# A change to a kernel

A Trainium2 kernel in Tile. Each change is traced through the code before it is run; then its result is given, and at the end why.

## The inputs

From the reference program:

~~~python
D_MODEL = 1024
BATCH = 1
SEQ = 256
DEPTH = 1
DEC_BATCH = 1
DEC_SEQ = 2048
PAST_LEN = 128
GRID_W = 64
WIN_ROWS = 8
WIN_COLS = 16
NA_HEADS = 8
NA_HEAD_DIM = D_MODEL // 16
NA_WIDTH = NA_HEADS * NA_HEAD_DIM
F_GROUPS = 8
F_GROUP_DIM = D_MODEL // 16
F_WIDTH = F_GROUPS * F_GROUP_DIM
MIX_WIDTH = NA_WIDTH + F_WIDTH
IN_WIDTH = 4 * NA_WIDTH + 2 * F_WIDTH
Q_BLOCK_COLS = 16
N_COL_BLOCKS = GRID_W // Q_BLOCK_COLS
K_SLAB_COLS = 2 * Q_BLOCK_COLS
RMS_EPS = 1e-6
NEG_INF = -1e30
kernel_name = 'hybrid_na_fourier_encoder'
_drawn_inputs = setup_inputs
def setup_inputs(seed: int = 0) -> dict:
    key = jax.random.key(seed)
    ks = jax.random.split(key, 12)
    f32 = jnp.float32
    nrm = lambda k, shp: jax.random.normal(k, shp, f32)
    return {
        'x_prompt': nrm(ks[0], (BATCH, SEQ, D_MODEL)),
        'x_sample': nrm(ks[1], (DEC_BATCH, DEC_SEQ, D_MODEL)),
        'w_in': nrm(ks[2], (DEPTH, D_MODEL, IN_WIDTH)) * D_MODEL ** -0.5,
        'rpb': nrm(ks[3], (DEPTH, NA_HEADS, 2 * WIN_ROWS - 1, 2 * WIN_COLS - 1)) * 0.5,
        'w_fourier': nrm(ks[4], (DEPTH, F_WIDTH, F_WIDTH)) * F_WIDTH ** -0.5,
        'b_fourier': nrm(ks[5], (DEPTH, F_WIDTH)) * 0.01,
        'g_pre': 1.0 + 0.1 * nrm(ks[6], (DEPTH, D_MODEL)),
        'g_na': 1.0 + 0.1 * nrm(ks[7], (DEPTH, NA_WIDTH)),
        'g_f': 1.0 + 0.1 * nrm(ks[8], (DEPTH, F_WIDTH)),
        'w_out': nrm(ks[9], (DEPTH, MIX_WIDTH, D_MODEL)) * MIX_WIDTH ** -0.5,
        'g_post': 1.0 + 0.1 * nrm(ks[10], (DEPTH, D_MODEL)),
    }
def setup_inputs(seed=0):
    import zlib
    import numpy as np
    out = dict(_drawn_inputs(seed))
    spreads = {}
    factors = {'b_fourier': 7.811}
    for name, (base, spread) in spreads.items():
        noise = np.random.default_rng([zlib.crc32(name.encode()), seed]).standard_normal(out[name].shape)
        drawn = base * np.exp(spread * noise) if base else spread * noise
        out[name] = __import__('jax').numpy.asarray(drawn.astype(out[name].dtype))
    for name, factor in factors.items():
        out[name] = (out[name] * factor).astype(out[name].dtype)
    return out
~~~

## The kernel

This version passes the check below. Parts that the changes do not touch are left out, as marked.

~~~python
from collections import deque
from contextlib import ExitStack
import numpy as np
import concourse.bacc as bacc
import concourse.bass as bass
import concourse.tile as tile
from concourse import mybir
from concourse.bass_utils import run_bass_kernel_spmd
F32 = mybir.dt.float32
F32R = mybir.dt.float32r
I32 = mybir.dt.int32
AF = mybir.ActivationFunctionType
ALU = mybir.AluOpType
PSUM = bass.MemoryType.PSUM
DRAM = bass.MemoryType.DRAM
TP, TS = 256, 2048
T = TP + TS
D = 1024
KC = 8
NA = 512
EPS = 1e-6
# ... lines 22 to 27 stand in the diff
    n1 = np.arange(128)
    f1 = np.zeros((128, 128))
    for k1 in range(64):
        f1[:, 2 * k1] = np.cos(2 * np.pi * ((k1 * n1) % 128) / 128)
        f1[:, 2 * k1 + 1] = np.sin(2 * np.pi * ((k1 * n1) % 128) / 128) if k1 else (-1.0) ** n1
    c["f1"] = f1
    nrm = 1.0 / np.sqrt(2048 * 64)
    n2 = np.arange(16)
    d = np.zeros((128, 16, 128))
    for g in range(16):
        for kl in range(4):
            k1 = 4 * g + kl
            for k2 in range(16):
                if k1:
                    k = k1 + 128 * k2
                elif k2 < 8:
                    k = 128 * k2
                else:
                    k = 64 + 128 * (k2 - 8)
                co = np.cos(2 * np.pi * ((n2 * k) % 2048) / 2048) * nrm
                si = np.sin(2 * np.pi * ((n2 * k) % 2048) / 2048) * nrm
                ca = k2 * 4 + kl
                cb = 64 + ca
                r0 = (kl * 2) * 16 + n2
                r1 = (kl * 2 + 1) * 16 + n2
# ... lines 53 to 73 left out
    for b in range(2):
        s = slice(64 * b, 64 * b + 64)
# ... lines 76 to 79 left out
    for p in range(128):
        cc = 31 - p % 32
        for b in range(2):
            qc = 32 * b + cc
            ws = min(max(qc - 8, 0), 48)
            kc = 24 * b + np.arange(40)
            cm[p, b] = np.where((kc >= ws) & (kc < ws + 16), 0.0, BIG)
# ... lines 87 to 92 left out
    c["rmask"] = rm
    return {k: np.ascontiguousarray(v.astype(np.float32)) for k, v in c.items()}
def layout(inp):
    a = {}
    x = np.concatenate([inp["x_prompt"].reshape(TP, D), inp["x_sample"].reshape(TS, D)], 0)
    a["xn"] = x
    a["xt"] = x.reshape(18, 128, KC, 128).transpose(0, 3, 2, 1)
    w = inp["w_in"][0].reshape(KC, 128, 6, 512)
    q, k, v, za, u, zf = [w[:, :, i] for i in range(6)]
    a["wvu"] = np.stack([m[:, :, h * 256:(h + 1) * 256].reshape(2, 4, 128, 256).transpose(0, 2, 1, 3)
                         for m in (v, u) for h in range(2)])
    a["wz"] = np.stack([m[:, :, h * 128:(h + 1) * 128].transpose(1, 0, 2) for m in (zf, za, k, q) for h in range(4)])
# ... lines 105 to 110 left out
    a["bf"] = inp["b_fourier"][0].reshape(4, 128).T
    a["gpre"] = inp["g_pre"][0].reshape(KC, 128).T
    a["gmix"] = np.concatenate([inp["g_na"][0], inp["g_f"][0]]).reshape(8, 128).T
    a["wo"] = inp["w_out"][0].reshape(2, 4, 128, D)
    a["gpost"] = inp["g_post"][0].reshape(1, D)
    return {k: np.ascontiguousarray(v) for k, v in a.items()}
def pbc(ap, n=128):
    return bass.AP(tensor=ap.tensor, offset=ap.offset, ap=[[0, n]] + [list(d) for d in ap.ap[1:]])
def newton(nc, y, s, t):
    if y.shape[-1] == 1:
        nc.vector.scalar_tensor_tensor(out=t, in0=y, scalar=s, in1=y, op0=ALU.mult, op1=ALU.mult)
    else:
        nc.vector.tensor_tensor(out=t, in0=y, in1=y, op=ALU.mult)
        nc.vector.tensor_tensor(out=t, in0=t, in1=s, op=ALU.mult)
    nc.vector.tensor_scalar(t, t, -0.5, 1.5, ALU.mult, ALU.add)
def rsqrt_act(nc, pool, dst, ssum, n, scale):
    s = pool.tile([128, n], F32, tag="rs", name="rs")
    nc.vector.tensor_scalar(s, ssum, scale, EPS, ALU.mult, ALU.add)
    y = pool.tile([128, n], F32, tag="ry", name="ry")
    nc.scalar.activation(y, s, AF.Sqrt)
    nc.vector.reciprocal(y, y)
    t = pool.tile([128, n], F32, tag="rt", name="rt")
    newton(nc, y, s, t)
    nc.vector.tensor_tensor(out=dst, in0=y, in1=t, op=ALU.mult)
def rsqrt_dve(nc, pool, dst, ssum, n, scale):
    s = pool.tile([128, n], F32, tag="ds", name="ds")
    nc.vector.tensor_scalar(s, ssum, scale, EPS, ALU.mult, ALU.add)
    i = pool.tile([128, n], I32, tag="di", name="di")
    nc.vector.tensor_scalar(i, s.bitcast(I32), 1, None, ALU.logical_shift_right)
    nc.vector.tensor_scalar(i, i, -1, 0x5F3759DF, ALU.mult, ALU.add)
    y = i.bitcast(F32)
    t = pool.tile([128, n], F32, tag="dt", name="dt")
    for k in range(3):
        newton(nc, y, s, t)
        o = dst if k == 2 else pool.tile([128, n], F32, tag="dy%d" % k, name="dy")
        nc.vector.tensor_tensor(out=o, in0=y, in1=t, op=ALU.mult)
        y = o
def mm3(nc, out, lh, ll, rh, rl, first, last):
    nc.tensor.matmul(out, lh, rh, start=first, stop=False)
    nc.tensor.matmul(out, lh, rl, start=False, stop=False)
    nc.tensor.matmul(out, ll, rh, start=False, stop=last)
def build(tc, A, O):
    nc = tc.nc
    es = ExitStack()
    es.enter_context(tc.manual_schedule(engines={mybir.EngineType.PE}))
    cst = es.enter_context(tc.tile_pool(name="cst", bufs=1))
    dr = es.enter_context(tc.tile_pool(name="dr", bufs=1, space=DRAM))
# ... lines 158 to 160 left out
    zD = dr.tile([2, 512, T], F32, name="zD")
# ... lines 162 to 165 left out
    oD = dr.tile([T, D], F32, name="oD")
    yD = dr.tile([2, 4, 128, T], F32, name="yD")
    ident = cst.tile([128, 128], F32, name="ident")
# ... lines 169 to 172 left out
    gmix = cst.tile([128, KC], F32, name="gmix")
# ... lines 174 to 176 left out
    invf = cst.tile([128, 18], F32, name="invf")
    inva = cst.tile([128, 18], F32, name="inva")
    dnyq = cst.tile([128, 2], F32, name="dnyq")
    cm = cst.tile([128, 2, 40], F32, name="cm")
    rmask = cst.tile([128, 11], F32, name="rmask")
# ... lines 182 to 184 left out
    st = ph.enter_context(tc.tile_pool(name="st", bufs=2))
    hp = ph.enter_context(tc.tile_pool(name="hp", bufs=1))
    ps = ph.enter_context(tc.tile_pool(name="psA", bufs=5, space=PSUM))
# ... lines 188 to 196 left out
    def split(raw, shape, g, eng):
        eng.tensor_tensor(out=raw, in0=raw, in1=g.unsqueeze(2).to_broadcast(shape), op=ALU.mult)
        wh = gt(shape, F32R, "wh")
        nc.scalar.copy(wh, raw)
        wl = gt(shape, F32R, "wl")
        nc.vector.tensor_tensor(out=wl, in0=raw, in1=wh.bitcast(F32), op=ALU.subtract)
        return wh, wl
    WS = [128, 4, 256]
# ... lines 205 to 210 left out
    raws = [load(WS, A["wvu"][0, 0], "wr")]
# ... lines 212 to 216 left out
    for j in range(2):
        wh = gt(WS, F32R, "wh")
        wl = gt(WS, F32R, "wl")
        w.append((wh, wl))
    def split0(j):
        wh, wl = w[j]
# ... lines 223 to 228 left out
    def proj_tok(out, cols, w):
        for k in range(KC):
            wh, wl = w[k // 4]
# ... lines 232 to 244 left out
    for c in range(18):
# ... lines 246 to 256 left out
        sq = st.tile([128, 128], F32, tag="sq", name="sq")
# ... lines 258 to 260 left out
        if c == 16:
            raws = load_vu(1)
# ... lines 263 to 283 left out
    raws = load_vu(2)
# ... lines 285 to 294 left out
    for half in range(2):
        w = split_vu(raws, nc.gpsimd)
        if half == 0:
            raws = load_vu(3)
        hs = slice(half * 256, half * 256 + 256)
# ... lines 300 to 322 left out
    for b in range(16):
        kind, blk = divmod(b, 4)
        wh, wl = nw
# ... lines 326 to 328 left out
        for cs in CH:
# ... lines 330 to 342 left out
            if kind < 2:
                nc.scalar.activation(f[:, :n], f[:, :n], AF.Silu)
                nc.sync.dma_start(zD[kind, rows, cs], f[:, :n])
            else:
                dst = kD if kind == 2 else qD
                fh = st.tile([128, 512], F32R, tag="fh", name="fh", bufs=2)
                nc.scalar.copy(fh[:, :n], f[:, :n])
                nc.gpsimd.tensor_tensor(out=f[:, :n].bitcast(F32R), in0=f[:, :n], in1=fh[:, :n].bitcast(F32),
                                        op=ALU.subtract)
                for i, src in enumerate((fh[:, :n].bitcast(F32), f[:, :n])):
                    nc.sync.dma_start(dst[blk, i, :, :, cs].rearrange("d h t -> h d t"), src)
# ... lines 354 to 362 left out
    def load_d(j):
        return load([128, 8, 128], A["d2"][:, 8 * j:8 * j + 8, :], "d2")
    zgs = [load_z(0)]
    d2 = [load_d(0)]
    zgs.append(load_z(1))
    d2.append(load_d(1))
    ph.close()
    kp0 = es.enter_context(tc.tile_pool(name="kp0", bufs=1, side="right"))
    tp = es.enter_context(tc.tile_pool(name="tp", bufs=1, side="right"))
    jl = es.enter_context(tc.tile_pool(name="jl", bufs=3, side="right"))
    pq_ = ExitStack()
    sqp = pq_.enter_context(tc.tile_pool(name="sqp", bufs=1, side="right"))
    sqs = sqp.tile([128, T], F32, name="sqs")
    ab = pf.enter_context(tc.tile_pool(name="ab", bufs=1))
    ps = pf.enter_context(tc.tile_pool(name="psF", bufs=4, space=PSUM))
    pg = ExitStack()
    sm = pg.enter_context(tc.tile_pool(name="smF", bufs=1))
    f256 = sm.tile([128, 2, 258], F32, name="f256")
    nc.sync.dma_start(f256, A["f256"])
    up = sm.tile([128, 2, 512], F32, name="up")
    nc.sync.dma_start(up, uD.rearrange("(t p) c -> p t c", p=128))
    cs2 = sm.tile([128, 2, 128], F32, name="cs2")
    nc.sync.dma_start(cs2, A["cs"])
    wf = sm.tile([128, 4, 512], F32, name="wf")
    nc.sync.dma_start(wf, A["wf"])
    AB = []
    for c in range(4):
        th = ab.tile([128, 2, NCOL], F32R, name=f"abh{c}")
        tl = ab.tile([128, 2, NCOL], F32R, name=f"abl{c}")
        AB.append((th, tl))
    def split_ps(dh, dl, src):
        nc.scalar.copy(dh, src)
        nc.vector.tensor_tensor(out=dl, in0=src, in1=dh.bitcast(F32), op=ALU.subtract)
    def stage2(gq, zg, c):
        th, tl = AB[c]
        p = ps.tile([128, 4, 128], F32, tag="b", name="pab")
# ... lines 399 to 401 left out
        for m in range(2):
            src = p[:, :, m * 64:m * 64 + 64].rearrange("p g (k l) -> p g k l", l=4)
            v = lambda a: a[:, m, :1024].rearrange("p (k q g l) -> p q g k l", k=16, q=4, g=4)[:, gq]
            split_ps(v(th), v(tl), src)
        if gq == 0:
            p = ps.tile([128, 2], F32, tag="a", name="pny")
            nc.tensor.matmul(p, zg[0][:, c * 128:c * 128 + 128], dnyq, start=True, stop=True)
            split_ps(th[:, :, 1024:1025], tl[:, :, 1024:1025], p.unsqueeze(2))
        if gq == 2:
            p = ps.tile([128, 2, 129], F32, tag="a", name="pup")
# ... lines 412 to 416 left out
    def pq(m):
        th, tl = [], []
        for c in range(4):
# ... lines 420 to 422 left out
            p = ps.tile([128, 512], F32, tag="a", name="ppq")
            nc.tensor.matmul(p, cs2[:, m, :], wf[:, c, :], start=True, stop=True)
            split_ps(h[:, c % 2, :], l[:, c % 2, :], p)
            th.append(h[:, c % 2, :])
            tl.append(l[:, c % 2, :])
        PQ.append((th, tl))
    for gq in range(4):
        for c in range(4):
            stage2(gq, zgs[gq], c)
        if gq < 2:
            zgs.append(load_z(gq + 2))
# ... lines 434 to 437 left out
    def load_k(pool, pr, nq=4):
        kk, jobs = [], []
        n = 2 * T // nq
        for i in range(2):
            t = pool.tile([128, 2, T], F32R, tag="k%d" % i, name="kt")
            kk.append(t.rearrange("p h (r c) -> p h r c", c=64))
            for q in range(nq):
                src = kD[pr, i].rearrange("d h t -> d (h t)")[:, q * n:q * n + n]
                src = bass.AP(tensor=src.tensor, offset=src.offset, ap=[[0, 2]] + [list(x) for x in src.ap])
                dst = t.rearrange("p h t -> p (h t)")[:, q * n:q * n + n].bitcast(F32)
                jobs.append((dst, src))
        return kk, jobs
    def load_t(pr):
        tt = tp.tile([128, 2, 2, 480], F32, tag="tt", name="tt")
        jobs = []
        R = A["rp"]
        for b in range(2):
            for rr in range(4):
                src = bass.AP(tensor=R.tensor, offset=R.offset + (rr * 96 + pr * 24) * 79 + (8 if b == 0 else 0),
                              ap=[[1, 32], [79, 24], [1, 40]])
                jobs.append((tt[32 * rr:32 * rr + 32, b].rearrange("p h (i x) -> p (h i) x", x=40), src))
        return tt, jobs
    def mask_t(tt, b, h):
# ... lines 461 to 474 stand in the diff
            t = jl.tile([128, 2, 128], F32, tag="vm", name="vm", bufs=6)
            blk = key % 9
            nc.sync.dma_start(t, vD[:, 4 * blk:4 * blk + 4, :, pr * 128:pr * 128 + 128]
                              .rearrange("b r c e -> (r c) b e"))
            vmain[pr, key] = t
# ... lines 480 to 486 stand in the diff
                g = dict(k0=4, nr=8, t0=4, blks=[1, 2])
            elif rb == 8:
                g = dict(k0=28, nr=8, t0=0, blks=[7 + 9, 8 + 9])
            else:
                g = dict(k0=4 * rb - 4, nr=11, t0=0, blks=[rb - 1, rb, rb + 1])
            g["rb"] = rb
            g["pr"] = pr
            for b in range(2):
                for h in range(2):
                    units.append((g, b, h))
        return units
    def prep(g):
        rb, pr = g["rb"], g["pr"]
        cs = slice(pr * 128, pr * 128 + 128)
        ts = slice(rb * 256, rb * 256 + 256)
        q = jl.tile([128, 2, 256], F32R, tag="q", name="q", bufs=3)
        nc.sync.dma_start(q.bitcast(F32), qD[pr, :, :, :, ts].rearrange("i d h t -> (i d) h t"))
        g["q"] = q
        g["v"] = [get_v(pr, x) for x in g["blks"]]
        ve = jl.tile([88, 2, 128], F32, tag="ve", name="ve", bufs=3)
        for b in range(2):
            c0 = 0 if b == 0 else 24
            nc.sync.dma_start(ve[:8 * g["nr"], b, :], vD[1 - b, g["k0"]:g["k0"] + g["nr"], c0:c0 + 8, cs])
        g["ve"] = ve
        za = jl.tile([128, 256], F32, tag="za", name="za", bufs=3)
        nc.sync.dma_start(za, zD[1, cs, ts])
        g["za"] = za
    U = [units_of(pr) for pr in range(4)]
    knext, jobs = load_k(kp0, 0, 2)
# ... lines 516 to 527 stand in the diff
    sm = pg.enter_context(tc.tile_pool(name="smY", bufs=2))
    m0 = sm.tile([128, 1], F32, name="m0", bufs=1)
    for e in range(4):
        Y = sm.tile([128, T], F32, tag="Y", name="Y", bufs=1)
        for ti in range(3):
            n = 386 if ti == 2 else 384
            cs = slice(384 * ti, 384 * ti + n)
            p1 = ps.tile([128, 512], F32, tag="a", name="py1")
            p2 = ps.tile([128, 512], F32, tag="b", name="py2")
            es_ = slice(e * 128, e * 128 + 128)
            for m, p in ((0, p1), (1, p2)):
                for c in range(4):
                    mm3(nc, p[:, :n], PQ[m][0][c][:, es_], PQ[m][1][c][:, es_],
                        AB[c][0][:, m, cs], AB[c][1][:, m, cs], c == 0, c == 3)
            t1 = sm.tile([128, 386], F32, tag="t1", name="t1", bufs=3)
            nc.scalar.activation(t1[:, :n], p1[:, :n], AF.Identity, bias=bfs[:, e:e + 1])
            if e == 0 and ti == 0:
                nc.scalar.activation(m0, t1[:, 0:1], AF.Exp, scale=0.0)
            def comb(out, sl, op, view=None):
                a, b = t1[:, sl], p2[:, sl]
                if view is not None:
                    a, b = view(a), view(b)
                nc.vector.tensor_tensor(out=out, in0=a, in1=b, op=op)
            nk = 4 if ti == 2 else 6
            k20 = 6 * ti
            v3 = lambda a: a.rearrange("p (k l) -> p k l", l=64)
            l0 = 1 if ti else 0
            Y3 = Y[:, TP:].rearrange("p (k l) -> p k l", l=128)
            comb(Y3[:, k20:k20 + nk, l0:64], slice(0, nk * 64), ALU.subtract, lambda a: v3(a)[:, :, l0:64])
            kend = 15 - k20 - nk
            comb(Y3[:, 15 - k20:kend if kend >= 0 else None:-1, 127:64:-1], slice(0, nk * 64), ALU.add,
# ... lines 559 to 561 left out
            if ti == 0:
                comb(Yt[:, 30:20:-2, 0:1], slice(64, 384), ALU.add, col)
            elif ti == 1:
                comb(Yt[:, 12:16:2, 0:1], slice(0, 128), ALU.subtract, col)
                comb(Yt[:, 20:16:-2, 0:1], slice(0, 128), ALU.add, col)
                comb(Yt[:, 1:9:2, 0:1], slice(128, 384), ALU.subtract, col)
                comb(Yt[:, 31:23:-2, 0:1], slice(128, 384), ALU.add, col)
            else:
                comb(Yt[:, 9:17:2, 0:1], slice(0, 256), ALU.subtract, col)
                comb(Yt[:, 23:15:-2, 0:1], slice(0, 256), ALU.add, col)
                comb(Y[:, TP + 1024:TP + 1025], slice(256, 257), ALU.subtract)
                comb(Y[:, 0:129], slice(257, 386), ALU.subtract)
                comb(Y[:, 255:128:-1], slice(258, 385), ALU.add)
        nc.sync.dma_start(yD[1, e], Y)
        for i in range(3):
            ts = slice(i * 768, i * 768 + 768)
            if e == 0:
                nc.scalar.activation(sqs[:, ts], Y[:, ts], AF.Square)
            else:
                sq = sm.tile([128, 768], F32, tag="sqf", name="sqf", bufs=2)
                nc.scalar.activation(sq, Y[:, ts], AF.Square)
# ... lines 583 to 595 stand in the diff
        p = ps.tile([128, 512], F32, tag="po", name="pr", bufs=2)
        nc.tensor.matmul(p[:1, :n], ones, sqs[:, js], start=True, stop=True)
        nc.scalar.copy(sqs[:1, js], p[:1, :n])
        if j == 4:
# ... lines 600 to 672 stand in the diff
            nc.sync.dma_start(oD[t * 128:t * 128 + 128, :], o)
        else:
            nc.vector.tensor_scalar(o[:, ns], p, invf[:, t:t + 1], None, ALU.mult)
    def a_norm(rb):
        p = ps.tile([128, 128], F32, tag="pv", name="pna")
# ... lines 678 to 845 stand in the diff
    arrays = {**layout({k: np.asarray(v) for k, v in inputs.items()}), **constants()}
    nc = bacc.Bacc("TRN2", target_bir_lowering=False, num_devices=1)
    A = {k: nc.dram_tensor(k, v.shape, mybir.dt.from_np(v.dtype), kind="ExternalInput").ap()
         for k, v in arrays.items()}
    O = {"yo": nc.dram_tensor("yo", (T, D), F32, kind="ExternalOutput").ap()}
    with tile.TileContext(nc) as tc:
        build(tc, A, O)
    r = run_bass_kernel_spmd(nc, [arrays], core_ids=[0])
    y = np.asarray(r.results[0]["yo"])
    return y[:TP].reshape(1, TP, D), y[TP:].reshape(1, TS, D)
~~~

## The check

Each version is built for the chip and then run in the instruction-level simulator with its race detector on. The run must end, and the outputs must be finite and agree with the reference within bounds. A version can fail by a data race, a semaphore race, a deadlock, NaN or inf, wrong values, a read of memory that it has not written, or a refusal by the build. The simulator fills memory that was never written with NaN and refuses most reads of bytes that still belong to an earlier tile. Tile gives a tile its slot at its first write; tiles of one tag take their slots in the order in which the code first writes them, while other ready work may be reordered; a deadlock over slots is found when the kernel is built.

## Change 1, to the kernel above

~~~diff
--- before.py
+++ after.py
@@ -22,6 +22,12 @@
 BIG = 1e30
 NCOL = 1154
 NG = 9
+ORDER = [0, 1, 8, 2, 3, 4, 5, 6, 7]
+LAG = 2
+FS = 9
+FN = 4
+YB = 3
+MAN = {mybir.EngineType.Activation, mybir.EngineType.DVE, mybir.EngineType.Pool}
 def constants():
     c = {}
     c["ident"] = np.eye(128, dtype=np.float32)
@@ -461,14 +467,10 @@
         v = tt[:, b, h].rearrange("p (i x) -> p i x", x=40)
         nc.gpsimd.tensor_tensor(out=v, in0=cm[:, b].unsqueeze(1).to_broadcast([128, 12, 40]), in1=v,
                                 op=ALU.subtract)
-    def mask_i(tt):
-        ti = tp.tile([128, 2, 2, 440], F32, tag="ti", name="ti")
-        for b in range(2):
-            for h in range(2):
-                nc.gpsimd.tensor_tensor(out=ti[:, b, h].rearrange("p (i x) -> p i x", x=40),
-                                        in0=tt[:, b, h, :440].rearrange("p (i x) -> p i x", x=40),
-                                        in1=rmask.unsqueeze(2).to_broadcast([128, 11, 40]), op=ALU.add)
-        return ti
+    def mask_i(ti, tt, b, h):
+        nc.gpsimd.tensor_tensor(out=ti[:, b, h].rearrange("p (i x) -> p i x", x=40),
+                                in0=tt[:, b, h, :440].rearrange("p (i x) -> p i x", x=40),
+                                in1=rmask.unsqueeze(2).to_broadcast([128, 11, 40]), op=ALU.add)
     vmain = {}
     def get_v(pr, key):
         if (pr, key) not in vmain:
@@ -480,7 +482,7 @@
         return vmain[pr, key]
     def units_of(pr):
         units = []
-        for rb in [0, 1, 8, 2, 3, 4, 5, 6, 7]:
+        for rb in ORDER:
             if rb == 0:
                 g = dict(k0=0, nr=4, t0=4, blks=[0])
             elif rb == 1:
@@ -516,12 +518,13 @@
     for d, x in jobs:
         nc.sync.dma_start(d, x)
     ttn, jobs = load_t(0)
+    tin = tp.tile([128, 2, 2, 440], F32, tag="ti", name="ti")
     for d, x in jobs:
         nc.sync.dma_start(d, x)
     for b in range(2):
         for h in range(2):
             mask_t(ttn, b, h)
-    tin = mask_i(ttn)
+            mask_i(tin, ttn, b, h)
     prep(U[0][0][0])
     prep(U[0][4][0])
     pg = ExitStack()
@@ -583,13 +586,16 @@
                 (nc.gpsimd if e < 3 else nc.vector).tensor_tensor(out=sqs[:, ts], in0=sqs[:, ts], in1=sq, op=ALU.add)
     pg.close()
     pf.close()
+    ET = mybir.EngineType
+    es.enter_context(tc.manual_schedule(engines=MAN))
     pt = ExitStack()
     jp = pt.enter_context(tc.tile_pool(name="jp", bufs=2))
     sm = pt.enter_context(tc.tile_pool(name="smA", bufs=2))
     ps = pt.enter_context(tc.tile_pool(name="psT", bufs=1, space=PSUM))
     ptb = [ps.tile([128, 512], F32, name=f"ptb{i}") for i in range(2)]
-    ysq = None
-    gpb = None
+    ysq = sm.tile([128, T], F32, name="ysq", bufs=1)
+    wo1 = sm.tile([128, 2, 4, D], F32R, name="wo1", bufs=1)
+    gpb = sm.tile([128, D], F32, name="gpb", bufs=1)
     def f_norm(j):
         js = slice(512 * j, min(T, 512 * j + 512))
         n = js.stop - js.start
@@ -600,73 +606,55 @@
             nc.sync.dma_start(sD, sqs[:1, :])
             ss = sm.tile([128, 18], F32, tag="ss", name="ss", bufs=1)
             nc.sync.dma_start(ss, sD.rearrange("o (t p) -> p (o t)", p=128))
-            rsqrt_dve(nc, sm, invf, ss, 18, 1.0 / 512)
-    def load_wo(half):
-        r = []
-        for c in range(4):
-            raw = sm.tile([128, D], F32, tag="of", name="wor")
-            nc.sync.dma_start(raw, A["wo"][half, c])
-            g = gmix[:, half * 4 + c:half * 4 + c + 1]
-            wh = sm.tile([128, D], F32R, tag="wo", name="woh", bufs=8)
-            nc.scalar.activation(wh, raw, AF.Copy, scale=g)
-            wl = sm.tile([128, D], F32R, tag="wo", name="wol", bufs=8)
-            nc.vector.scalar_tensor_tensor(out=wl, in0=raw, scalar=g, in1=wh.bitcast(F32), op0=ALU.mult,
-                                           op1=ALU.subtract)
-            r.append((wh, wl))
-        return r
+            return ss
+    def wo_load(half, c):
+        raw = sm.tile([128, D], F32, tag="of", name="wor")
+        nc.sync.dma_start(raw, A["wo"][half, c])
+        return raw
+    def wo_split(half, c, raw, wh, wl):
+        g = gmix[:, half * 4 + c:half * 4 + c + 1]
+        nc.scalar.activation(wh[:, c], raw, AF.Copy, scale=g)
+        nc.vector.scalar_tensor_tensor(out=wl[:, c], in0=raw, scalar=g, in1=wh[:, c].bitcast(F32), op0=ALU.mult,
+                                       op1=ALU.subtract)
+    tiles = [{"t": t, "half": 1} for t in range(18)]
+    tiles += [{"t": 2 * rb + j, "half": 0} for rb in ORDER for j in range(2)]
+    for a, b in zip(tiles, tiles[1:]):
+        a["next"], b["prev"] = b, a
     def ys_load(d):
         t, half = d["t"], d["half"]
         ts = slice(t * 128, t * 128 + 128)
         n = 4 if half else 3
-        raw = sm.tile([128, 4, 128], F32, tag="yr", name="yr")
-        nc.sync.dma_start(raw[:, :n], yD[half, :n, :, ts].rearrange("c p t -> p c t"))
+        d["raw"] = sm.tile([128, 4, 128], F32, tag="yr", name="yr")
+        nc.sync.dma_start(d["raw"][:, :n], yD[half, :n, :, ts].rearrange("c p t -> p c t"))
         if half:
-            z = sm.tile([128, 4, 128], F32, tag="yz", name="yz", bufs=1)
-            nc.sync.dma_start(z, zD[0, :, ts].rearrange("(c p) t -> p c t", p=128))
-            nc.gpsimd.tensor_tensor(out=raw, in0=raw, in1=z, op=ALU.mult)
-        d["raw"] = raw
+            d["z"] = sm.tile([128, 4, 128], F32, tag="yz", name="yz", bufs=1)
+            nc.sync.dma_start(d["z"], zD[0, :, ts].rearrange("(c p) t -> p c t", p=128))
+    def ys_mul(d):
+        if d["half"]:
+            nc.gpsimd.tensor_tensor(out=d["raw"], in0=d["raw"], in1=d["z"], op=ALU.mult)
     def ys_split(d):
-        t, n = d["t"], 4 if d["half"] else 3
-        raw = d["raw"]
+        n = 4 if d["half"] else 3
         h = sm.tile([128, 4, 128], F32R, tag="yh", name="yh")
         l = sm.tile([128, 4, 128], F32R, tag="yl", name="yl")
-        parts = [(slice(0, n), raw[:, :n])]
-        if n == 3:
-            parts.append((3, d["last"][:, (t % 2) * 128:(t % 2) * 128 + 128]))
-        for i, src in parts:
-            nc.scalar.copy(h[:, i], src)
-            nc.vector.tensor_tensor(out=l[:, i], in0=src, in1=h[:, i].bitcast(F32), op=ALU.subtract)
-        d["hl"] = (h, l)
-    fq = deque()
-    def run_piece():
-        fn, n, d = fq.popleft()
-        if "raw" not in d:
-            ys_load(d)
-        if "hl" not in d:
-            ys_split(d)
-        fn(d, n)
-        if fq:
-            e = fq[0][2]
-            if e is d and len(fq) > 1:
-                e = fq[1][2]
-            if e is not d:
-                if "raw" not in e:
-                    ys_load(e)
-                elif "hl" not in e:
-                    ys_split(e)
-    def out_half(hl, wo, n):
-        h, l = hl
-        ns = slice(n * 512, n * 512 + 512)
-        p = ps.tile([128, 512], F32, tag="po", name="po", bufs=2)
-        for c in range(4):
-            mm3(nc, p, h[:, c], l[:, c], wo[c][0][:, ns], wo[c][1][:, ns], c == 0, c == 3)
-        return p
-    def f_piece(state, n):
-        t = state["t"]
+        d["h"], d["l"] = h, l
+        nc.scalar.copy(h[:, :n], d["raw"][:, :n])
+        nc.vector.tensor_tensor(out=l[:, :n], in0=d["raw"][:, :n], in1=h[:, :n].bitcast(F32), op=ALU.subtract)
+    def ys_last(d):
+        h, l, src = d["h"], d["l"], d["last"]
+        nc.scalar.copy(h[:, 3], src)
+        nc.vector.tensor_tensor(out=l[:, 3], in0=src, in1=h[:, 3].bitcast(F32), op=ALU.subtract)
+    def ox_load(d):
+        t = d["t"]
+        tr = slice(t * 128, t * 128 + 128)
+        d["of"] = sm.tile([128, D], F32, tag="of", name="of2")
+        nc.sync.dma_start(d["of"], oD[tr, :])
+        d["xt"] = sm.tile([128, D], F32, tag="xt", name="xt")
+        nc.sync.dma_start(d["xt"], A["xn"][tr, :])
+    def f_evac(d, n, p):
+        t = d["t"]
         if n == 0:
-            state["o"] = sm.tile([128, D], F32, tag="xt", name="ofs")
-        p = out_half(state["hl"], wo, n)
-        o = state["o"]
+            d["o"] = sm.tile([128, D], F32, tag="xt", name="ofs")
+        o = d["o"]
         ns = slice(n * 512, n * 512 + 512)
         if n:
             nc.scalar.activation(o[:, ns], p, AF.Copy, scale=invf[:, t:t + 1])
@@ -678,168 +666,279 @@
         for j in range(2):
             t = 2 * rb + j
             nc.tensor.matmul(p[:, j:j + 1], ysq[:, t * 128:t * 128 + 128], ones, start=True, stop=True)
-        rsqrt_dve(nc, sm, inva[:, 2 * rb:2 * rb + 2], p[:, :2], 2, 1.0 / 512)
-    def a_piece(state, n):
-        t = state["t"]
+        rsq_ops(inva[:, 2 * rb:2 * rb + 2], p[:, :2], 2, 1.0 / 512, None)
+    def a_evac(d, n, p):
+        t = d["t"]
         tr = slice(t * 128, t * 128 + 128)
         if n == 0:
-            if t % 2 == 0:
-                a_norm(t // 2)
-            of = sm.tile([128, D], F32, tag="of", name="of2")
-            nc.sync.dma_start(of, oD[tr, :])
-            xt = sm.tile([128, D], F32, tag="xt", name="xt")
-            nc.sync.dma_start(xt, A["xn"][tr, :])
-            state["of"], state["xt"] = of, xt
-            state["sa"] = sm.tile([128, 4], F32, tag="sa", name="sa")
-        p = out_half(state["hl"], wo, n)
-        of, xt, sa = state["of"], state["xt"], state["sa"]
+            d["sa"] = sm.tile([128, 4], F32, tag="sa", name="sa")
+        of, xt, sa = d["of"], d["xt"], d["sa"]
         ns = slice(n * 512, n * 512 + 512)
         nc.vector.scalar_tensor_tensor(out=of[:, ns], in0=p, scalar=inva[:, t:t + 1], in1=of[:, ns],
                                        op0=ALU.mult, op1=ALU.add)
         jk = sm.tile([128, 512], F32, tag="jk", name="jk", bufs=1)
         nc.scalar.activation(jk, of[:, ns], AF.Square, accum_out=sa[:, n:n + 1])
         nc.gpsimd.tensor_tensor(out=of[:, ns], in0=of[:, ns], in1=gpb[:, ns], op=ALU.mult)
-        if n:
-            nc.vector.tensor_tensor(out=sa[:, 2:3], in0=sa[:, 0:1], in1=sa[:, 1:2], op=ALU.add)
-            rsqrt_dve(nc, sm, sa[:, 3:4], sa[:, 2:3], 1, 1.0 / D)
-            for ns in (slice(0, 512), slice(512, 1024)):
-                nc.vector.scalar_tensor_tensor(out=xt[:, ns], in0=of[:, ns], scalar=sa[:, 3:4], in1=xt[:, ns],
-                                               op0=ALU.mult, op1=ALU.add)
-                nc.sync.dma_start(O["yo"][tr, ns], xt[:, ns])
-    for t in range(18):
-        s = {"t": t, "half": 1}
-        for n in range(2):
-            fq.append((f_piece, n, s))
-    for pr in range(4):
-        kk, tt = knext, ttn
-        units = U[pr]
-        def scores(g, b, h):
-            n = g["nr"] * 40
-            kh, kl = kk
-            s = ps.tile([128, 440], F32, tag="s", name="s", bufs=3)
-            ql = g["q"][:, h, 128 * b:128 * b + 128]
-            ks = (slice(None), h, slice(g["k0"], g["k0"] + g["nr"]), slice(24 * b, 24 * b + 40))
-            nc.tensor.matmul(s[:, :n], ql, kh[ks], start=True, stop=False)
-            nc.tensor.matmul(s[:, :n], ql, kl[ks], start=False, stop=True)
-            w = jp.tile([128, 440], F32, tag="w", name="w", bufs=3)
-            m = jp.tile([128, 4], F32, tag="m", name="m", bufs=4)
-            tv = tin[:, b, h, :] if g["nr"] == 11 else tt[:, b, h, g["t0"] * 40:g["t0"] * 40 + n]
-            nc.vector.tensor_tensor_reduce(out=w[:, :n], in0=s[:, :n], in1=tv, scale=1.0, scalar=3.0e38,
-                                           op0=ALU.add, op1=ALU.min, accum_out=m[:, 0:1])
-            nc.scalar.activation(w[:, :n], w[:, :n], AF.Exp, bias=m[:, 0:1], scale=-1.0, accum_out=m[:, 1:2])
-            nc.vector.reciprocal(m[:, 2:3], m[:, 1:2])
-            e = jp.tile([128, 440], F32, tag="e", name="e", bufs=3)
-            w3 = w[:, :n].rearrange("p (i x) -> p i x", x=40)
-            nm = g["nr"] * 32
-            x0, xe = (0, 32) if b == 0 else (8, 0)
-            nc.gpsimd.tensor_scalar(e[:, :nm].rearrange("p (i x) -> p i x", x=32), w3[:, :, x0:x0 + 32],
-                                    m[:, 2:3], 1.0, ALU.mult, ALU.mult)
-            nc.gpsimd.tensor_scalar(e[:, nm:n].rearrange("p (i x) -> p i x", x=8), w3[:, :, xe:xe + 8],
-                                    m[:, 2:3], 1.0, ALU.mult, ALU.mult)
-            return e
-        def chunks(g):
-            nr = g["nr"]
-            res = []
-            for j, v in enumerate(g["v"]):
-                res.append((128 * j, min(128, nr * 32 - 128 * j), v))
-            res.append((nr * 32, nr * 8, g["ve"]))
-            return res
-        cnt = [0]
-        def transp(g, b, h, w):
-            p = ptb[cnt[0] % 2]
-            ch = chunks(g)
-            for j, (c0, nk, v) in enumerate(ch):
-                nc.tensor.transpose(p[:nk, j * 128:j * 128 + 128], w[:, c0:c0 + nk], ident)
-            o = jp.tile([128, 512], F32, tag="pt", name="pt", bufs=4)
-            n = len(ch) * 128
-            if cnt[0] % 2 or (pr == 3 and cnt[0] % 8):
-                nc.scalar.copy(o[:, :n], p[:, :n])
+        if n == 0:
+            d["open"] = True
+            dq.append(lambda: nc.vector.tensor_scalar(sa[:, 2:3], sa[:, 0:1], 1.0 / D, EPS, ALU.mult, ALU.add))
+        else:
+            rsq_ops(sa[:, 3:4], sa[:, 1:2], 1, 1.0 / D, sa[:, 2:3])
+            for x in range(2):
+                dq.append(lambda x=x: a_out(d, x))
+    def a_out(d, x):
+        t = d["t"]
+        tr = slice(t * 128, t * 128 + 128)
+        of, xt, sa = d["of"], d["xt"], d["sa"]
+        ns = slice(512 * x, 512 * x + 512)
+        if True:
+            nc.vector.scalar_tensor_tensor(out=xt[:, ns], in0=of[:, ns], scalar=sa[:, 3:4], in1=xt[:, ns],
+                                           op0=ALU.mult, op1=ALU.add)
+            nc.sync.dma_start(O["yo"][tr, ns], xt[:, ns])
+        if x:
+            del d["open"]
+    fq = deque((d, n) for d in tiles for n in range(2))
+    cur = []
+    dq = deque()
+    def dstep(k=2):
+        while k and dq:
+            dq.popleft()()
+            k -= 1
+    def rsq_ops(dst, ssum, n, scale, add):
+        V = nc.vector
+        c = {}
+        def first():
+            c["s"] = sm.tile([128, n], F32, tag="ds%d" % n, name="ds")
+            c["i"] = sm.tile([128, n], I32, tag="di%d" % n, name="di")
+            c["t"] = sm.tile([128, n], F32, tag="dt%d" % n, name="dt")
+            c["y"] = c["i"].bitcast(F32)
+            if n == 1:
+                V.scalar_tensor_tensor(out=c["s"], in0=ssum, scalar=scale, in1=add, op0=ALU.mult, op1=ALU.add)
             else:
-                nc.vector.tensor_copy(o[:, :n], p[:, :n])
-            cnt[0] += 1
-            return o
-        def pv(g, b, pts):
-            p = ps.tile([128, 128], F32, tag="pv", name="pv")
-            ch = chunks(g)
-            for j, (c0, nk, v) in enumerate(ch):
-                for h in range(2):
-                    hs = slice(64 * h, 64 * h + 64)
-                    nc.tensor.matmul(p[hs, :], v[:nk, b, hs], pts[h][:nk, j * 128:j * 128 + 128],
-                                     start=j == 0, stop=j == len(ch) - 1)
-            rb = g["rb"]
-            r3 = lambda a: a.rearrange("p (r c) -> p r c", c=64)[:, :, 32 * b:32 * b + 32]
-            ts = slice(rb * 256, rb * 256 + 256)
-            p3 = p.rearrange("p (r c) -> p r c", c=32)[:, :, ::-1]
-            nc.vector.tensor_tensor(out=r3(g["y"]), in0=p3, in1=r3(g["za"]), op=ALU.mult)
-            if pr == 0:
-                nc.scalar.activation(r3(ysq[:, ts]), p3, AF.Square)
+                V.tensor_scalar(c["s"], ssum, scale, EPS, ALU.mult, ALU.add)
+        def half_step(k):
+            y, s, t = c["y"], c["s"], c["t"]
+            if k == 0:
+                if n == 1:
+                    V.scalar_tensor_tensor(out=t, in0=y, scalar=s, in1=y, op0=ALU.mult, op1=ALU.mult)
+                else:
+                    V.tensor_tensor(out=t, in0=y, in1=y, op=ALU.mult)
+            elif k == 1:
+                V.tensor_tensor(out=t, in0=t, in1=s, op=ALU.mult)
+            elif k == 2:
+                V.tensor_scalar(t, t, -0.5, 1.5, ALU.mult, ALU.add)
             else:
-                sq = jp.tile([128, 4, 32], F32, tag="sqa", name="sqa", bufs=2)
-                nc.scalar.activation(sq, p3, AF.Square)
-                nc.gpsimd.tensor_tensor(out=r3(ysq[:, ts]), in0=r3(ysq[:, ts]), in1=sq, op=ALU.add)
-            if b == 1:
-                if pr < 3:
-                    nc.sync.dma_start(yD[0, pr, :, ts], g["y"])
-                else:
-                    for j in range(2):
-                        s = {"t": 2 * rb + j, "half": 0, "last": g["y"]}
-                        for n in range(2):
-                            fq.append((a_piece, n, s))
-        ws, pts = {}, {}
-        L1, L2 = 2, 1
-        nu = len(units)
-        if pr == 3:
-            while fq:
-                run_piece()
-            wo = load_wo(0)
-            gpb = sm.tile([128, D], F32, name="gpb", bufs=1)
-            nc.sync.dma_start(gpb, pbc(A["gpost"]))
-        jobs, tjobs = [], []
-        for i in range(nu + L1 + L2):
-            if i < nu:
-                g, b, h = units[i]
-                if b == 0 and h == 0:
-                    if i + 8 < nu:
-                        prep(units[i + 8][0])
-                    elif pr < 3:
-                        prep(U[pr + 1][i + 8 - nu][0])
-                    g["y"] = jp.tile([128, 256], F32, tag="y", name="y", bufs=3)
-                if i == 4 and pr:
-                    tin = mask_i(tt)
-                if i == 13 and pr < 3:
-                    ttn, tjobs = load_t(pr + 1)
-                if tjobs and i % 2 == 0:
-                    nc.sync.dma_start(*tjobs.pop(0))
-                if pr < 3 and i in (31, 32, 33, 34):
-                    mask_t(ttn, (i - 31) // 2, (i - 31) % 2)
-                if pr == 0 and i == 1:
-                    ysq = sm.tile([128, T], F32, name="ysq", bufs=1)
-                    wo = load_wo(1)
-                if pr == 0 and 3 <= i < 8:
-                    f_norm(i - 3)
-                if pr == 0 and i == 8:
+                o = dst if k == 4 else sm.tile([128, n], F32, tag="dy%d" % n, name="dy")
+                V.tensor_tensor(out=o, in0=y, in1=t, op=ALU.mult)
+                c["y"] = o
+        if n == 1:
+            dq.append(first)
+        else:
+            first()
+        dq.append(lambda: V.tensor_scalar(c["i"], c["s"].bitcast(I32), 1, None, ALU.logical_shift_right))
+        dq.append(lambda: V.tensor_scalar(c["i"], c["i"], -1, 0x5F3759DF, ALU.mult, ALU.add))
+        for r in range(3):
+            for k in (0, 2, 3 + (r == 2)) if n == 1 else (0, 1, 2, 3 + (r == 2)):
+                dq.append(lambda k=k: half_step(k))
+    def fill(k):
+        while k > 0:
+            if not cur:
+                if not fq:
+                    return
+                d, n = fq[0]
+                if n == 0 and not d["half"] and "last" not in d:
+                    return
+                fq.popleft()
+                e = d.get("next")
+                if n == 0:
+                    if not d["half"]:
+                        ys_last(d)
+                    if e:
+                        ys_mul(e)
+                        if "next" in e:
+                            ys_load(e["next"])
+                elif e:
+                    ys_split(e)
+                    dstep()
+                    if not e["half"]:
+                        while "open" in d["prev"]:
+                            dstep()
+                        ox_load(e)
+                cur.append([d, n, 0, ps.tile([128, 512], F32, tag="po", name="po", bufs=2)])
+            d, n, j, p = cur[0]
+            half, t = d["half"], d["t"]
+            if not half and t % 2 == 0 and n == 0 and j == 6:
+                a_norm(t // 2)
+            ns = slice(n * 512, n * 512 + 512)
+            c, x = divmod(j, 3)
+            wh, wl = WO[half]
+            lh = d["l"] if x == 2 else d["h"]
+            rh = wl if x == 1 else wh
+            nc.tensor.matmul(p, lh[:, c], rh[:, c, ns], start=j == 0, stop=j == 11)
+            k -= 1
+            cur[0][2] += 1
+            if j == 11:
+                cur.pop()
+                if not half and n == 0 and t % 2 == 0:
+                    dstep(99)
+                (f_evac if half else a_evac)(d, n, p)
+    cnt = [0]
+    def scores(u):
+        g, b, h = u["g"], u["b"], u["h"]
+        nr = g["nr"]
+        n = nr * 40
+        kh, kl = KK[u["pr"]]
+        s = ps.tile([128, 440], F32, tag="s", name="s", bufs=3)
+        ql = g["q"][:, h, 128 * b:128 * b + 128]
+        ks = (slice(None), h, slice(g["k0"], g["k0"] + nr), slice(24 * b, 24 * b + 40))
+        nc.tensor.matmul(s[:, :n], ql, kh[ks], start=True, stop=False)
+        nc.tensor.matmul(s[:, :n], ql, kl[ks], start=False, stop=True)
+        w = jp.tile([128, 440], F32, tag="w", name="w", bufs=3)
+        m = jp.tile([128, 4], F32, tag="m", name="m", bufs=4)
+        tv = TI[u["pr"]][:, b, h, :] if nr == 11 else TT[u["pr"]][:, b, h, g["t0"] * 40:g["t0"] * 40 + n]
+        nc.vector.tensor_tensor_reduce(out=w[:, :n], in0=s[:, :n], in1=tv, scale=1.0, scalar=3.0e38,
+                                       op0=ALU.add, op1=ALU.min, accum_out=m[:, 0:1])
+        dstep()
+        nc.scalar.activation(w[:, :n], w[:, :n], AF.Exp, bias=m[:, 0:1], scale=-1.0, accum_out=m[:, 1:2])
+        u["w"], u["m"] = w, m
+    def soft(u):
+        w, m, nr = u["w"], u["m"], u["g"]["nr"]
+        n = nr * 40
+        nc.vector.reciprocal(m[:, 2:3], m[:, 1:2])
+        dstep()
+        e = jp.tile([128, 440], F32, tag="e", name="e", bufs=3)
+        w3 = w[:, :n].rearrange("p (i x) -> p i x", x=40)
+        nm = nr * 32
+        x0, xe = (0, 32) if u["b"] == 0 else (8, 0)
+        nc.gpsimd.tensor_scalar(e[:, :nm].rearrange("p (i x) -> p i x", x=32), w3[:, :, x0:x0 + 32],
+                                m[:, 2:3], 1.0, ALU.mult, ALU.mult)
+        nc.gpsimd.tensor_scalar(e[:, nm:n].rearrange("p (i x) -> p i x", x=8), w3[:, :, xe:xe + 8],
+                                m[:, 2:3], 1.0, ALU.mult, ALU.mult)
+        u["e"] = e
+    def chunks(g):
+        nr = g["nr"]
+        res = []
+        for j, v in enumerate(g["v"]):
+            res.append((128 * j, min(128, nr * 32 - 128 * j), v))
+        res.append((nr * 32, nr * 8, g["ve"]))
+        return res
+    def transp(u):
+        p = ptb[cnt[0] % 2]
+        ch = chunks(u["g"])
+        for j, (c0, nk, v) in enumerate(ch):
+            nc.tensor.transpose(p[:nk, j * 128:j * 128 + 128], u["e"][:, c0:c0 + nk], ident)
+        o = jp.tile([128, 512], F32, tag="pt", name="pt", bufs=4)
+        n = len(ch) * 128
+        if cnt[0] % 2 or (u["pr"] == 3 and cnt[0] % 8):
+            nc.scalar.copy(o[:, :n], p[:, :n])
+        else:
+            nc.vector.tensor_copy(o[:, :n], p[:, :n])
+        dstep()
+        cnt[0] += 1
+        u["pt"] = o
+    def pv(u0, u1):
+        g, b, pr = u1["g"], u1["b"], u1["pr"]
+        p = ps.tile([128, 128], F32, tag="pv", name="pv")
+        ch = chunks(g)
+        for j, (c0, nk, v) in enumerate(ch):
+            for h, u in ((0, u0), (1, u1)):
+                hs = slice(64 * h, 64 * h + 64)
+                nc.tensor.matmul(p[hs, :], v[:nk, b, hs], u["pt"][:nk, j * 128:j * 128 + 128],
+                                 start=j == 0, stop=j == len(ch) - 1)
+        rb = g["rb"]
+        r3 = lambda a: a.rearrange("p (r c) -> p r c", c=64)[:, :, 32 * b:32 * b + 32]
+        ts = slice(rb * 256, rb * 256 + 256)
+        p3 = p.rearrange("p (r c) -> p r c", c=32)[:, :, ::-1]
+        if b == 0:
+            g["y"] = jp.tile([128, 256], F32, tag="y", name="y", bufs=YB)
+        nc.vector.tensor_tensor(out=r3(g["y"]), in0=p3, in1=r3(g["za"]), op=ALU.mult)
+        dstep()
+        if pr == 0:
+            nc.scalar.activation(r3(ysq[:, ts]), p3, AF.Square)
+        else:
+            sq = jp.tile([128, 4, 32], F32, tag="sqa", name="sqa", bufs=2)
+            nc.scalar.activation(sq, p3, AF.Square)
+            nc.gpsimd.tensor_tensor(out=r3(ysq[:, ts]), in0=r3(ysq[:, ts]), in1=sq, op=ALU.add)
+        if b == 1:
+            if pr < 3:
+                nc.sync.dma_start(yD[0, pr, :, ts], g["y"])
+            else:
+                for d in tiles[18:]:
+                    if d["t"] // 2 == rb:
+                        d["last"] = g["y"][:, (d["t"] % 2) * 128:(d["t"] % 2) * 128 + 128]
+    UU = [dict(pr=pr, g=g, b=b, h=h) for pr in range(4) for g, b, h in U[pr]]
+    NU = len(UU) // 4
+    WO = {1: (wo1[:, 0], wo1[:, 1])}
+    KK = {0: knext}
+    TT, TI = {0: ttn}, {0: tin}
+    jobs, tjobs = [], []
+    raws = {}
+    for s in range(len(UU) + LAG + 2):
+        pr, i = divmod(s, NU)
+        if s < len(UU):
+            u = UU[s]
+            if s + 8 < len(UU) and u["b"] == 0 and u["h"] == 0:
+                prep(UU[s + 8]["g"])
+        if pr < 3:
+            if i == (9 if pr == 0 else 4):
+                if pr == 0:
                     pq_.close()
                     kp1 = pt.enter_context(tc.tile_pool(name="kp1", bufs=1, side="right"))
-                ws[i] = scores(g, b, h)
-                if pr == 0 and i == 0:
-                    for x in ptb:
-                        nc.vector.memset(x, 0.0)
-                if i == (8 if pr == 0 else 4) and pr < 3:
-                    knext, jobs = load_k(kp1 if pr % 2 == 0 else kp0, pr + 1, 8)
-                if jobs and (i % 2 == 1 or pr == 0 and i in (10, 12)):
-                    d, x = jobs.pop(0)
-                    nc.sync.dma_start(d, x)
-            if fq and (i >= 10 if pr == 3 else (pr * nu + i) % 3 == 2 and (pr or i >= 8)):
-                run_piece()
-            j = i - L1
-            if 0 <= j < nu:
-                pts[j] = transp(*units[j], ws.pop(j))
-            j = i - L1 - L2
-            if 0 <= j < nu and units[j][2] == 1:
-                pv(units[j][0], units[j][1], (pts.pop(j - 1), pts.pop(j)))
-        assert not jobs and not tjobs
-    while fq:
-        run_piece()
+                KK[pr + 1], jobs = load_k(kp0 if pr % 2 else kp1, pr + 1, 8)
+            if jobs and (i % 2 == 1 or pr == 0 and i in (10, 12)):
+                nc.sync.dma_start(*jobs.pop(0))
+            if i == 13:
+                TT[pr + 1], tjobs = load_t(pr + 1)
+            if tjobs and i % 2 == 0:
+                nc.sync.dma_start(*tjobs.pop(0))
+        if pr == 0 and i < 4:
+            raws[i] = wo_load(1, i)
+        if s == 0:
+            ys_load(tiles[0])
+        if s == FS - 2:
+            ys_mul(tiles[0])
+            ys_load(tiles[1])
+        if s == FS - 1:
+            ys_split(tiles[0])
+        if s == 3 * NU:
+            kt = [kp0.tile([128, 2, T], F32R, tag="k%d" % x, name="kt") for x in range(2)]
+            WO[0] = [k.rearrange("p h t -> p (h t)")[:, :4 * D].rearrange("p (c n) -> p c n", c=4) for k in kt]
+            nc.sync.dma_start(gpb, pbc(A["gpost"]))
+        if pr == 3 and i < 4:
+            raws[i] = wo_load(0, i)
+        if s < len(UU):
+            scores(u)
+        if s == 0:
+            for x in ptb:
+                nc.vector.memset(x, 0.0)
+        if 0 < s <= len(UU):
+            soft(UU[s - 1])
+        if pr == 0 and FN <= i < FN + 5:
+            ss = f_norm(i - FN)
+        if s >= FS:
+            fill(4 if s < 3 * NU + 8 else 12)
+        j = s - LAG
+        if 0 <= j < len(UU):
+            transp(UU[j])
+        j = s - LAG - 1
+        if 0 <= j < len(UU) and UU[j]["h"] == 1:
+            pv(UU[j - 1], UU[j])
+        if pr == 0 and 2 <= i < 6:
+            wo_split(1, i - 2, raws.pop(i - 2), *WO[1])
+        if pr == 3 and 2 <= i < 6:
+            wo_split(0, i - 2, raws.pop(i - 2), *WO[0])
+        if s == FN + 6:
+            rsqrt_dve(nc, sm, invf, ss, 18, 1.0 / 512)
+        if pr < 3 and 31 <= i < 35:
+            mask_t(TT[pr + 1], (i - 31) // 2, (i - 31) % 2)
+        if 0 < pr < 4 and i in (2, 4, 6, 8):
+            if i == 2:
+                TI[pr] = tp.tile([128, 2, 2, 440], F32, tag="ti", name="ti")
+            x = i // 2 - 1
+            mask_i(TI[pr], TT[pr], x // 2, x % 2)
+    while fq or cur:
+        fill(12)
+    dstep(99)
     pt.close()
     es.close()
 def kernel(**inputs):
~~~

### Trace

1. The diff in order.
 - Constants `ORDER`, `LAG`, `FS`, `FN`, `YB`, and `MAN` (ACT, DVE, Pool).
 - `mask_i` now writes one (b, h) of a `ti` tile that the caller allocates (tag "ti").
 - A second `manual_schedule(engines=MAN)` is entered after `pf.close()`.
 - `ysq`, `wo1` and `gpb` are made up front. `wo1` replaces tag "wo"; `WO[0]` lies in the `kp0` tiles k0 and k1.
 - `f_norm` returns `ss`. The `wo_load`/`wo_split` pair uses tag "of".
 - `ys_load`, `ys_mul`, `ys_split` and `ys_last` use tags yr, yz, yh and yl. `ox_load` uses of and xt.
 - `rsq_ops` and `dq` use tags ds, di, dt and dy with suffix 1 or 2. `a_out` clears "open".
 - `fill` issues output matmuls in pieces (tag po). `scores`, `soft`, `transp` and `pv` form one flat pipeline over 144 units, and y is allocated in `pv`.

2. PSUM banks: ptb0 and ptb1 (2), po (2), s (3), pv (1, also used by `a_norm`) make 8. This fits.

3. SBUF, bytes per partition.
 - smA: of 8192, wo1 32768, yr 4096, yz 2048, yh 4096, yl 4096, xt 8192, jk 2048, ysq 9216, gpb 4096, small tags about 1120, and fourteen new slots of 32 for the suffixed tags (dy1 existed already), 448. Sum 80416.
 - jp: w 5280, e 5280, pt 8192, y 3072, sqa 1024, m 128. Sum 22976.
 - tp 14720, kp0 plus kp1 73728, jl 18432.
 - The total is 210272, plus the printed constants at about 1150. The Trainium skill's SBUF page gives about 208 KiB usable, 212992. Some constants are left out, so the total cannot be closed. The growth is only the 448 bytes, since wo1 equals the eight old "wo" slots.

4. With ACT, DVE and Pool in program order, can a tile's first write come before the release it needs?
 - w (3): written at s=u, last read in `soft` at u+1.
 - e (3): written at u+1, read at u+2.
 - pt (4): written at u+2, read at u+3 or u+4.
 - m (4): last read at u+1.
 All of these are released before reuse.

5. Does `y` with YB=3 run out in pr 3, where `ys_last` is its final reader? F work is 18·24=432 matmuls. Steps 9 to 115 issue 107·4=428. Step 116 issues 12: the last 4 of F and 8 of the A half. After that A has 8+12(s-116). The odd tile of group k starts at A matmul 48k+24, so it is popped at s=118+4k, and `ys_last` is emitted there. Group k+3 first writes y at s=112+4(k+3)=124+4k. For k=0 that is 118 against 124, for k=5 it is 138 against 144. The release always comes first in program order.

6. Is "last" set before it is needed? `pv` with b=1 of group k is at s=114+4k, and the even tile is popped at 116+4k. The early return in `fill` is therefore not taken, and it would only postpone work.

7. Output tags. `ox_load(e)` is emitted when (d, 1) is popped, after `while "open" in d["prev"]: dstep()`. For A tile 1, prev is A tile 0. Its `a_evac(.,1)` has already queued both `a_out` calls, so the loop ends and the previous "of" and "xt" are released. For the first A tile's `ox_load`, `d["prev"]` is F tile 16, which never has "open". F tiles skip the loop. At that first `ox_load` (s=114) the "of" raws were last read at s=113, and the xt slot came from F tile 16. `sa` of tile m is first written at s=117+2m; tile m-2 was drained at s=115+2m.

8. Raws. `wo_load(1, 2)` at s=2 asks for a third "of" slot, while `wo_split(1, 0)` follows in the same step. Does this cycle? The load is on SP, outside `MAN`. The split needs raw 0 and earlier ACT and DVE work only, none of it fed by raw 2. Steps 108 to 113 repeat the shape. No cycle.

9. Prep. At s=4g the third later group is loaded, while za and ve of group g-1 are read until s=4g+2. The v tiles may wait as well: key 5 at s=12 may need the slot of key 16 or 17, which are read until s=14. Could `ox_load` at s=121 sit behind such a load and stop DVE at 123? SP is not in the manual set, and ready work may pass a DMA that lacks a slot. This order is not forced, so nothing closes into a cycle.

10. yr (2) and yz (1). At the pop of (d, 0), `ys_mul(e)` precedes `ys_load(e["next"])`, and d's raw was split one pop earlier. At the start, tile 0 is loaded at s=0, multiplied at 7 and split at 8; tile 1 is loaded at 7; tile 0 is popped at 9. yh and yl hold d and e only.

11. K and WO. k jobs number 16. In pr 0, odd i from 9 to 35 gives 14, and 10 and 12 add two. In pr 1 and 2, odd i from 5 to 35 gives 16. `KK[2]` lives in kp0 and is last read at s=107. `WO[0]` is first written at s=110 in 4096 of 4608 columns, and first multiplied at s=116, after the splits at 110 to 113. `wo1` is split at s=2 to 5, before the first fill at 9.

12. Tables. tt jobs number 8, at even i from 14 to 28, then masks at 31 to 34. `TT[pr]` is read by short groups (i<12) and by `mask_i` up to i=8, before the reload at 13. `TI[pr]` is written at i=2, 4, 6 and 8 and read from i=12. Each `mask_i` follows the mask of its own slice, the first call included.

13. Norms. `f_norm` runs at s=4 to 8, before sqs closes at 9. `invf` is written at s=10; the first `f_evac` is at s=11. `a_norm` at j=6 queues the root, and `dstep(99)` empties the queue before the even tile's `a_evac`; it covers both columns of `inva`. ysq is written over its whole width in pr 0, and its pr 3 sums precede "last".

14. Is the delayed root right? sa2 = sa0/D+EPS is queued first, then s = sa1/D+sa2. n=1 runs steps 0, 2, 3 or 4; n=2 runs 0, 1, 2, 3 or 4. The third round writes dst. `k` and `x` are bound as defaults. At most about 30 entries remain at the end, below 99.

15. Uninitialised reads. `ptb` is cleared at s=0 before the first transpose at s=2. `h[:, 3]` comes from `ys_last` before its matmuls. `oD` for t=0 is stored long before s=114. `gpb` is loaded at 108. Pool operands are all SBUF, as the skill's PSUM page requires; PSUM is read by ACT and DVE only.

16. Nothing found leads to a failure. The riskiest new access is y's reuse in `pv`, closed by the count in step 5. What remains open is the unseen constants' bytes and the nested manual scheduling. The forecast is that the version passes.

Verdict before the run: it passes the check (chance of passing: 82 in 100).

### Result

The version passed the check.

## Why change 1 passed

A near version deadlocked:

~~~text
DeadlockException: Deadlock detected!
Tile vm_10158 (needed by I-10159, InstDMACopy from kernel.py::479) is waiting for a slot of tag 'vm' (without tag= or offset=, a tile's tag is its name) of pool 'jl' (bufs=6); all of that tag's slots are held by vm_9523, vm_9525, vm_9659, vm_9661, vm_9805, vm_9928.
Tile ve_10160 (needed by I-10161, InstDMACopy from kernel.py::511) is waiting for a slot of tag 've' (without tag= or offset=, a tile's tag is its name) of pool 'jl' (bufs=3); all of that tag's slots are held by ve_9663, ve_9807, ve_9930.
[cut]
~~~

From that version to this one (the hunks that bear on the fault; 4 others are left out):

~~~diff
--- before.py
+++ after.py
@@ -703,28 +706,39 @@
             k -= 1
     def rsq_ops(dst, ssum, n, scale, add):
-        s = sm.tile([128, n], F32, tag="ds", name="ds")
-        i = sm.tile([128, n], I32, tag="di", name="di")
         V = nc.vector
+        c = {}
         def first():
+            c["s"] = sm.tile([128, n], F32, tag="ds%d" % n, name="ds")
+            c["i"] = sm.tile([128, n], I32, tag="di%d" % n, name="di")
+            c["t"] = sm.tile([128, n], F32, tag="dt%d" % n, name="dt")
+            c["y"] = c["i"].bitcast(F32)
             if n == 1:
-                V.scalar_tensor_tensor(out=s, in0=ssum, scalar=scale, in1=add, op0=ALU.mult, op1=ALU.add)
+                V.scalar_tensor_tensor(out=c["s"], in0=ssum, scalar=scale, in1=add, op0=ALU.mult, op1=ALU.add)
             else:
-                V.tensor_scalar(s, ssum, scale, EPS, ALU.mult, ALU.add)
-        dq.append(first)
-        dq.append(lambda: V.tensor_scalar(i, s.bitcast(I32), 1, None, ALU.logical_shift_right))
-        dq.append(lambda: V.tensor_scalar(i, i, -1, 0x5F3759DF, ALU.mult, ALU.add))
-        y = i.bitcast(F32)
-        t = sm.tile([128, n], F32, tag="dt", name="dt")
-        for k in range(3):
-            o = dst if k == 2 else sm.tile([128, n], F32, tag="dy%d" % k, name="dy")
-            if n == 1:
-                dq.append(lambda y=y: V.scalar_tensor_tensor(out=t, in0=y, scalar=s, in1=y, op0=ALU.mult,
-                                                             op1=ALU.mult))
+                V.tensor_scalar(c["s"], ssum, scale, EPS, ALU.mult, ALU.add)
+        def half_step(k):
+            y, s, t = c["y"], c["s"], c["t"]
+            if k == 0:
+                if n == 1:
+                    V.scalar_tensor_tensor(out=t, in0=y, scalar=s, in1=y, op0=ALU.mult, op1=ALU.mult)
+                else:
+                    V.tensor_tensor(out=t, in0=y, in1=y, op=ALU.mult)
+            elif k == 1:
+                V.tensor_tensor(out=t, in0=t, in1=s, op=ALU.mult)
+            elif k == 2:
+                V.tensor_scalar(t, t, -0.5, 1.5, ALU.mult, ALU.add)
             else:
-                dq.append(lambda y=y: V.tensor_tensor(out=t, in0=y, in1=y, op=ALU.mult))
-                dq.append(lambda: V.tensor_tensor(out=t, in0=t, in1=s, op=ALU.mult))
-            dq.append(lambda: V.tensor_scalar(t, t, -0.5, 1.5, ALU.mult, ALU.add))
-            dq.append(lambda y=y, o=o: V.tensor_tensor(out=o, in0=y, in1=t, op=ALU.mult))
-            y = o
+                o = dst if k == 4 else sm.tile([128, n], F32, tag="dy%d" % n, name="dy")
+                V.tensor_tensor(out=o, in0=y, in1=t, op=ALU.mult)
+                c["y"] = o
+        if n == 1:
+            dq.append(first)
+        else:
+            first()
+        dq.append(lambda: V.tensor_scalar(c["i"], c["s"].bitcast(I32), 1, None, ALU.logical_shift_right))
+        dq.append(lambda: V.tensor_scalar(c["i"], c["i"], -1, 0x5F3759DF, ALU.mult, ALU.add))
+        for r in range(3):
+            for k in (0, 2, 3 + (r == 2)) if n == 1 else (0, 1, 2, 3 + (r == 2)):
+                dq.append(lambda k=k: half_step(k))
     def fill(k):
         while k > 0:
~~~

The easiest break is the single "pv" slot. `a_norm` writes a "pv" tile on PE, and `pv(...)` needs that slot again in the same step, on manually ordered engines.

At s=120, `fill` issues A matmuls 45 to 56. Matmul 48 ends the odd tile, and `a_evac` queues 12 root entries and 2 `a_out` calls. Then j=6 of the next even tile calls `a_norm`. In this version `else: first()` emits the read of `p[:, :2]` at once, so the slot is freed before `pv` asks for it.

The near version had `dq.append(first)` for both widths, putting that read behind 14 entries. `transp` pops two. Then `pv` places its multiply on DVE before the read: the multiply waits for PE's matmuls, they wait for the slot, and the slot waits for a read later in DVE's order. The code closes the cycle. The rule: under manual program order, a single-slot tag deadlocks when the read that frees its slot comes later in the engine's order than an instruction that depends on the tag's next tile.

The message names only waiters on "vm" and "ve". Those tiles are freed by `pv` matmuls, so they are likely downstream victims. It is cut before any "pv" or DVE entry. The "ds1"/"ds2" tags keep the immediate n=2 allocation apart from n=1 tiles still queued. The "open" guard orders `a_out` before reuse of "of" and "xt". Whether it was needed too is not run.

On a chip. No chip run of this version is shown, and a pass in the simulator leaves that open.

The trace in hindsight. The forecast was right, but the deciding place was not tested. Step 2 records "pv (1, also used by `a_norm`)", and step 4 then checks only w, e, pt and m.

Step 13 says "`a_norm` at j=6 queues the root"; false for its first operation, since n=2 takes `else: first()` and reads PSUM at once. That is the line that matters.

Step 9 says "the third later group is loaded"; `prep(UU[s + 8]["g"])` at s=4g loads group g+2, the second later.

Step 7 rightly closes the "of"/"xt" guard, and the counts of step 5 recount correctly. Step 3 rested on left-out constants and step 9 on assumed SP reordering. The pass settles both doubts for this build.

To carry over. When DVE work is deferred through a queue under manual engine order, find each deferred read that frees a single-slot PSUM tag. Check that it is emitted before any DVE instruction that depends on the tag's next tile.
